# A change to a kernel

A Trainium2 kernel in raw Bass. Each change is traced through the code before it is run; then its result is given, and at the end why.

## The inputs

From the reference program:

~~~python
D_MODEL = 1024
BATCH = 1
SEQ = 256
DEPTH = 2
CTX_LEN = 256
GRID_W = 64
CONV_DIM = 512
CONV_K = 31
NA_HEADS = 8
HEAD_DIM = 64
NA_DIM = NA_HEADS * HEAD_DIM
NA_KH_MAX = 8
NA_KW = 16
ROPE_THETA = 10000.0
FFN_DIM = 2816
FFN_CONV_K = 3
N_BRANCH = 2
EPS = 1e-6
GLU_END = 2 * CONV_DIM
QKV_END = GLU_END + 3 * NA_DIM
IN_DIM = QKV_END + N_BRANCH * D_MODEL
N_MIXERS = 2
SB_HEADS = 16
SB_HEAD_DIM = D_MODEL // SB_HEADS
Q_BLOCK = 128
D_RNN = (D_MODEL * 5) // 4
LRU_BLOCKS = 10
LRU_BLOCK_W = D_RNN // LRU_BLOCKS
CONV_W = 4
LRU_C = 8.0
D_FF = ((8 * D_MODEL // 3 + 127) // 128) * 128
N_SUB = 3
MACARON_W = 0.5
N_SB_LAYERS = (DEPTH + 1) // 2
N_LRU_LAYERS = DEPTH // 2
_drawn_inputs = setup_inputs
def setup_inputs(seed=0):
    out = dict(first_inputs(seed))
    for name, value in second_inputs(seed + 1).items():
        if name != "x":
            out[name + "_2"] = value
    return out
def setup_inputs(seed=0):
    import zlib
    import numpy as np
    out = dict(_drawn_inputs(seed))
    spreads = {}
    factors = {'norm1_g': 8.0,
     'conv_dw_b': 6.096,
     'conv_ln_g': 8.0,
     'conv_ln_b': 8.0,
     'na_rpb': 8.0,
     'norm2_g': 5.443,
     'ffn_dw_b': 4.849,
     'lru_b_r_2': 7.524,
     'lru_b_i_2': 3.331,
     'final_norm_g_2': 2.803}
    for name, (base, spread) in spreads.items():
        noise = np.random.default_rng([zlib.crc32(name.encode()), seed]).standard_normal(out[name].shape)
        drawn = base * np.exp(spread * noise) if base else spread * noise
        out[name] = jnp.asarray(drawn.astype(out[name].dtype))
    for name, factor in factors.items():
        out[name] = (out[name] * factor).astype(out[name].dtype)
    return out
~~~

## The kernel

This version passes the check below. Parts that the changes do not touch are left out, as marked.

~~~python
from contextlib import ExitStack
from dataclasses import dataclass
import numpy as np
import concourse.bass as bass
from concourse import mybir
P = 128
D = 1024
T = 256
DC = D // P
GRID_W = 64
CONV_C, CONV_K = 4, 31
PAD = CONV_K // 2
UW = T + 2 * PAD + 2
HD = 64
NA_H, NA_C = 8, 4
SB_H = 16
FC = 22
FA = 12
RC = 10
LRU_SLAB = (3, 2)
# ... lines 21 to 27 stand in the diff
EPS = 1e-6
N_MOD_A, N_MOD_B = 6 * D // 256, 9 * D // 256
N_MOD = 2 * N_MOD_A + 2 * N_MOD_B
N_FIRST = 8
N_DOUBLE = N_MOD_A + 9
SERIES = 10
# ... lines 34 to 38 left out
RADD = bass.bass_isa.ReduceOp.add
AXX = mybir.AxisListType.X
def param_columns():
    at, n = {}, 0
# ... lines 43 to 50 left out
        at[name] = (n, k)
        n += k
    return at, n
PCOL, NPARAM = param_columns()
TCOL = {"ident": (0, 128), "ones": (128, 128), "ntri": (256, 128), "nones": (384, 128), "cos": (512, 256),
# ... lines 56 to 75 left out
def build(nc, a):
# ... lines 77 to 81 left out
    def norm(x, kind, l, v, need, dest="h"):
# ... lines 83 to 102 left out
    def ffn_b(l, f, sub, mods=1):
# ... lines 104 to 136 left out
    of_kind, seen, before, n_h, n_bias, had_x = {}, {}, None, 0, 0, False
# ... lines 138 to 185 left out
    with ExitStack() as ctx:
        def sb(name, shape, dt=F32):
            return ctx.enter_context(nc.sbuf_tensor(name, shape, dt))
        def sem(name):
            return ctx.enter_context(nc.semaphore(name))
# ... lines 191 to 198 left out
        e_hi, e_lo = e_both[:, 0], e_both[:, 1]
        e_plain = nc.alloc_sbuf_tensor_at("e_plain", [P, 2, FC, T], F32, offset=e_at)
# ... lines 201 to 206 left out
        small = sb("small", [P, 8, RC])
        arena = sb("arena", [P, 11392])
        bias = sb("bias", [P, 2, 2, 256])
        idle = sb("idle", [P, T], F32R)
        masks = bias[:].rearrange("p a b c -> p (a b c)")[:, 0:NMASK]
        def view(at, *shape):
            n = int(np.prod(shape))
            v = arena[:, at:at + n]
# ... lines 215 to 219 left out
        dst = {"q": view(0, NA_C, T), "k": view(1024, NA_C, T), "kc": view(3072, NA_C, T),
               "v": view(2048, 2, 512), "vc": view(4096, 2, 512),
               "sbq": view(0, DC, T), "sbk": view(2048, DC, T), "sbv": view(4096, 2, D)}
        u_pad = view(5120, CONV_C, UW)
        cy = view(5120 + CONV_C * UW, CONV_C, T)
        free0 = 5120 + CONV_C * (UW + T)
        att_p = view(free0, 2, 2, 512)
        att_pt = view(free0 + 2048, 2, 4, T)
# ... lines 228 to 234 stand in the diff
        nrm = view(2048, 4, T)
        sb_z = view(6144, 2, 3, 384)
        l_gate, l_x, l_r = (view(RC * T * k, RC, T) for k in range(3))
        l_i, l_t = e_plain[:, 0, RC:2 * RC, :], e_plain[:, 1, RC:2 * RC, :]
        assert free0 + 4096 <= 11392 and 3 * RC * T <= 11392 and 6144 + 2304 <= 11392
        mod_first = [e_plain[:, e, DC * k:DC * (k + 1), :].rearrange("p a b -> p (a b)")
                     .rearrange("p (c k) -> p c k", c=2) for e in range(2) for k in range(2)] \
            + [view(9216, 2, D), modraw[:]]
        unused = res["x"][:, 0:4, :].rearrange("p a b -> p (a b)")
# ... lines 244 to 249 stand in the diff
        def pview(name, k):
            at, n = PCOL[name]
            return par[:, at:at + n].rearrange("p (c k) -> p c k", k=k)
        def table(name):
            at, n = TCOL[name]
            return tab[:, at:at + n]
        raw_in = [[sem(f"raw_in{p}{f}") for f in range(2)] for p in range(2)]
        hi_ready, lo_ready = sem("hi_ready"), sem("lo_ready")
        half_done = sem("half_done")
        setup_in = [sem(f"setup_in{k}") for k in range(4)]
        first_in = [sem(f"first_in{k}") for k in range(N_FIRST)]
        mod_in = [sem("mod_in0"), sem("mod_in1")]
        mod_done, mod_ctx_done = sem("mod_done"), sem("mod_ctx_done")
        vec_in = [sem(f"vec_in{k}") for k in range(3)]
        c_ready, masks_in, eps_set = sem("c_ready"), sem("masks_in"), sem("eps_set")
        dve_chain, act_chain = sem("dve_chain"), sem("act_chain")
        updated = sem("updated")
        sq_ready, sq_added, sum_ready, log_ready, std_ready = (
            sem(k) for k in ("sq_ready", "sq_added", "sum_ready", "log_ready", "std_ready"))
        norm_ready, hn_hi, hn_lo = sem("norm_ready"), sem("hn_hi"), sem("hn_lo")
        norm_out = sem("norm_out")
        glu_sig, glu_mul = sem("glu_sig"), sem("glu_mul")
        q_copied, r_copied, q_roped, v_copied = (sem(k) for k in ("q_copied", "r_copied", "q_roped", "v_copied"))
        conv_tap = sem("conv_tap")
        ln_sum, ln_centred, ln_sq, ln_var, ln_ms, ln_std = (sem(f"ln_{k}") for k in
# ... lines 275 to 281 stand in the diff
        up_lin, up_tap, up_silu, up_mul, up_hi, up_lo = (sem(f"up_{k}") for k in
                                                         ("lin", "tap", "silu", "mul", "hi", "lo"))
        upb_silu, upb_mul, upb_hi, upb_lo = (sem(f"upb_{k}") for k in ("silu", "mul", "hi", "lo"))
        st_z, st_ln, st_sp, st_r, st_v, st_w, st_o, st_hi, st_lo = (
            sem(f"st_{k}") for k in ("z", "ln", "sp", "r", "v", "w", "o", "hi", "lo"))
        lin_lin, lin_tap, lin_hi, lin_lo = (sem(f"lin_{k}") for k in ("lin", "tap", "hi", "lo"))
        lru_gates, lru_exp, lru_sq, lru_root, lru_y, lru_hi, lru_lo = (
            sem(f"lru_{k}") for k in ("gates", "exp", "sq", "root", "y", "hi", "lo"))
        stored, idle_set = sem("stored"), sem("idle_set")
        block = ctx.enter_context(nc.Block())
        def sweep(eng, s, body):
            n = s.bodies
# ... lines 294 to 301 left out
        def following(s, b, p, last):
            if p == 0:
                return s, b, 1
            if last:
                return (s.nxt, 0, 0) if s.nxt is not None else None
            return s, b + 1, 0
        def after_next(s, b, p, last):
            if last:
                return (s.nxt, 0, p) if s.nxt is not None else None
            return s, b + 1, p
        def prepare(split, s, b, p, last):
            split(following(s, b, p, last), 1)
            split(after_next(s, b, p, last), 0)
        def late(n):
            return after_next(n["before"], n["before"].bodies - 1, 1, True)
        def gate_chunks(b, p):
            at = sum(LRU_SLAB) * b + sum(LRU_SLAB[:p])
# ... lines 319 to 322 left out
        def wait_up(eng, s, value):
            if not isinstance(value, int) or value > 0:
                eng.wait_ge(s, value)
        @block.sync
        def _(sp):
# ... lines 328 to 350 left out
            for what, s in plan:
                if what == "norm" and s["kind"] == "fa":
                    sp.wait_ge(att_max, NA_H * n_attn)
# ... lines 354 to 383 left out
        def _(act):
            chain = [0]
            def link(ins):
                chain[0] += 1
                ins.then_inc(act_chain, 1)
                act.wait_ge(act_chain, chain[0])
            def split_hi(nx, f):
                if nx is None:
                    return
                s, b, p = nx
                g, w = s.g0 + 2 * b + p, s.width[p] // 2
                act.wait_ge(raw_in[p][f], 16 * (s.g0 // 2) + 16 + 16 * b)
                wait_up(act, half_done, 2 * g - 3 + f)
                nc.scalar.activation(w_hi[:, p, HALF * f:HALF * f + w], raw[:, p, HALF * f:HALF * f + w], ACT.Copy)\
                    .then_inc(hi_ready, 1)
# ... lines 399 to 404 left out
            nc.scalar.activation(small[:, 1, :], small[:, 0, :], ACT.Exp, scale=-1.0).then_inc(c_ready, 1)
            for g, f in ((0, 0), (0, 1), (1, 0)):
                split_hi((first, 0, g), f)
            def do_norm(n):
# ... lines 409 to 429 left out
                nc.scalar.activation(nrm[:, 1, :], nrm[:, 2, :], ACT.Exp, scale=-0.5).then_inc(std_ready, 1)
# ... lines 431 to 437 left out
            def do_glu(s):
                def body(b, is_first, last):
                    for p in range(2):
                        g, e = s.g0 + 2 * b + p, s.e0 + 2 * b + p
                        prepare(split_hi, s, b, p, last)
                        act.wait_ge(half_done, 2 * g + 2)
                        wait_up(act, glu_mul, e - 1)
                        nc.scalar.activation(scr[:, p, 0, :], pb[p][:, 1, 0:T], ACT.Sigmoid).then_inc(glu_sig, 1)
                sweep(act, s, body)
            def do_q(s):
                r = s.arg
                def body(b, is_first, last):
                    for p in range(2):
# ... lines 451 to 453 left out
                        act.wait_ge(half_done, 2 * g + 2)
# ... lines 455 to 457 left out
                        else:
                            o = dst[r["dst"]][:, j:j + 2, :]
                        nc.scalar.activation(o, pb[p][:, :, 0:T], ACT.Copy, scale=r["scale"])\
                            .then_inc(r_copied if r["rope"] else q_copied, 1)
                sweep(act, s, body)
            def do_v(s):
                def body(b, is_first, last):
                    for p in range(2):
                        g = s.g0 + 2 * b + p
                        j = 256 * (2 * b + p)
                        prepare(split_hi, s, b, p, last)
                        act.wait_ge(half_done, 2 * g + 2)
                        nc.scalar.activation(dst[s.arg["dst"]][:, :, j:j + 256], pb[p][:, :, 0:T], ACT.Copy)\
# ... lines 471 to 513 stand in the diff
                            act.wait_ge(ln_centred, 2 * i + k + 1)
                            nc.scalar.activation(ln_y[:, 2 * k:2 * k + 2, :], cy[:, 2 * k:2 * k + 2, :], ACT.Square)\
                                .then_inc(ln_sq, 1)
                    if h == LN_AT + 1:
                        act.wait_ge(ln_ms, i + 1)
                        link(nc.scalar.activation(ln_r[:, 2, :], ln_r[:, 0, :], ACT.Ln))
                        nc.scalar.activation(ln_r[:, 1, :], ln_r[:, 2, :], ACT.Exp, scale=-0.5).then_inc(ln_std, 1)
                for k in range(CONV_C):
                    act.wait_ge(ln_scaled, CONV_C * i + k + 1)
                    link(nc.scalar.activation(ln_y[:, k, :], cy[:, k, :], ACT.Silu, bias=pcol(f"ln_b{l}", k),
                                              scale=pcol(f"ln_g{l}", k)))
                    nc.scalar.activation(e_hi[:, k, :], ln_y[:, k, :], ACT.Copy).then_inc(ln_hi, 1)
                for f in range(4):
                    nc.scalar.activation(gates[:, :, 2 * f:2 * f + 2, :], gates[:, :, 2 * f:2 * f + 2, :],
                                         ACT.Sigmoid).then_inc(gm_sig, 1)
            def do_merge(s):
                def body(b, is_first, last):
                    for p in range(2):
                        prepare(split_hi, s, b, p, last)
                        for f in range(2):
                            k = 2 * (2 * b + p) + f
                            act.wait_ge(gm_sum, 2 * s.e0 + k + 1)
                            nc.scalar.activation(e_hi[:, 8 + k, :], scr2[:, 0, f, :], ACT.Copy).then_inc(gm_hi, 1)
# ... lines 537 to 558 left out
            def do_upa(s):
                l = s.arg["l"]
                taps, fb = pview(f"ffn_w{l}", 3), pview(f"ffn_b{l}", 1)
                def step(b, p, last, has_tail):
# ... lines 563 to 568 left out
                    act.wait_ge(half_done, 2 * g + 2)
                    wait_up(act, up_lo, e - 1)
                    nc.scalar.activation(scr[:, p, 0, :], pb[p][:, 0, 0:T], ACT.Identity,
                                         bias=fb[:, j, :], scale=taps[:, j, 1:2])
                    nc.scalar.activation(scr[:, p, 1, :], pb[p][:, 1, 0:T], ACT.Identity,
                                         bias=fb[:, FC + j, :], scale=taps[:, FC + j, 1:2]).then_inc(up_lin, 1)
                    if has_tail:
                        act.wait_ge(up_mul, e)
                        nc.scalar.activation(e_hi[:, j - 1, :], scr[:, 1 - p, 0, :], ACT.Copy).then_inc(up_hi, 1)
# ... lines 578 to 585 left out
                nc.scalar.activation(e_hi[:, FC - 1, :], scr[:, 1, 0, :], ACT.Copy).then_inc(up_hi, 1)
            def do_upb(s):
                def step(b, p, last, has_tail):
# ... lines 589 to 591 left out
                    if has_tail:
                        act.wait_ge(upb_mul, e)
                        nc.scalar.activation(e_hi[:, j - 1, :], scr[:, 1 - p, 1, :], ACT.Copy).then_inc(upb_hi, 1)
                    act.wait_ge(half_done, 2 * g + 2)
                    nc.scalar.activation(scr[:, p, 0, :], pb[p][:, 0, 0:T], ACT.Silu).then_inc(upb_silu, 1)
# ... lines 597 to 601 left out
                nc.scalar.activation(e_hi[:, FC - 1, :], scr[:, 1, 1, :], ACT.Copy).then_inc(upb_hi, 1)
            def do_stick(n):
                act.preload_act_table_set("natural_log_exp_and_others")
                for h in range(SB_H + 2):
                    if h < SB_H:
# ... lines 607 to 613 left out
                        nc.scalar.activation(w, w, ACT.Ln, bias=1.0).then_inc(st_ln, 1)
                    if 1 <= h <= SB_H:
                        k = h - 1
                        act.wait_ge(st_v, k + 1)
                        nc.scalar.activation(sb_z[:, k % 2, 2, :], sb_z[:, k % 2, 1, :], ACT.Exp).then_inc(st_w, 1)
                    if h >= 2:
# ... lines 620 to 622 left out
                        nc.scalar.activation(e_hi[r:r + HD, k // 2, :], ps_o[r:r + HD, k % 2, 0:T],
                                             ACT.Copy).then_inc(st_hi, 1)
            def do_lin(s):
                w = pview("lru_w", 4)
                def step(b, p, last, has_tail):
# ... lines 628 to 630 left out
                    act.wait_ge(half_done, 2 * g + 2)
                    nc.scalar.activation(l_gate[:, j, :], pb[p][:, 0, 0:T], ACT.Gelu_apprx_tanh)
                    nc.scalar.activation(l_x[:, j, :], pb[p][:, 1, 0:T], ACT.Identity,
                                         bias=pview("lru_b", 1)[:, j, :], scale=w[:, j, 3:4]).then_inc(lin_lin, 1)
# ... lines 635 to 686 left out
        def _(dve):
            chain = [0]
            def link(ins):
                chain[0] += 1
                ins.then_inc(dve_chain, 1)
                dve.wait_ge(dve_chain, chain[0])
            def split_lo(nx, f):
                if nx is None:
                    return
                s, b, p = nx
                g, w = s.g0 + 2 * b + p, s.width[p] // 2
                at = slice(HALF * f, HALF * f + w)
                dve.wait_ge(hi_ready, 2 * g + f + 1)
                nc.vector.tensor_tensor(w_lo[:, p, at], raw[:, p, HALF * f:HALF * f + w], w_hi[:, p, at].bitcast(F32),
                                        ALU.subtract).then_inc(lo_ready, 1)
# ... lines 702 to 711 left out
            def mods(s, b, p):
                if s is first and b == 0:
                    for m in range(2 + 3 * p, 5 + 3 * p):
                        columns(m, mod_first[m % 6], 0, 0, True)
                    if p == 1:
                        one_mod(s.m0, s.m0)
                    return
                if s.mods == 2:
                    one_mod(s.m0 + 2 * b + p, s.m0)
                if s.mods == 1:
                    one_mod(s.m0 + b, s.m0, (p,))
            def one_mod(m, m0, halves=(0, 1)):
                at = m if isinstance(m, int) else m0
# ... lines 725 to 754 left out
            nc.vector.memset(small[:, 0, :], EPS).then_inc(eps_set, 1)
# ... lines 756 to 779 left out
            def do_norm(n):
# ... lines 781 to 804 left out
                for k in range(DC):
                    dve.wait_ge(hn_hi, DC * n["ih"] + k + 1)
                    nc.vector.scalar_tensor_tensor(out=h_lo[:, k, :], in0=nsq[:, k, :], scalar=cols[:, 1, k:k + 1],
                                                   in1=h_hi[:, k, :].bitcast(F32), op0=ALU.add,
                                                   op1=ALU.subtract).then_inc(hn_lo, 1)
# ... lines 810 to 823 left out
            def conv_piece(l, k0, i):
                n0, n1 = CONV_AT[k0:k0 + 2]
                w = pview(f"conv_w{l}", CONV_K)
                base = conv_n * i
                if k0 == 0:
                    dve.wait_ge(glu_mul, 4 * (i + 1))
                for n in range(n0, n1):
                    t, j = n // CONV_C, n % CONV_C
                    o, u = cy[:, j, :], u_pad[:, j, t:t + T]
                    if t == 0:
                        ins = nc.vector.tensor_scalar(o, u, w[:, j, 0:1], pcol(f"conv_b{l}", j), ALU.mult, ALU.add)
                    else:
                        dve.wait_ge(conv_tap, base + n - CONV_C + 1)
                        ins = nc.vector.scalar_tensor_tensor(out=o, in0=u, scalar=w[:, j, t:t + 1], in1=o,
                                                             op0=ALU.mult, op1=ALU.add)
                    ins.then_inc(conv_tap, 1)
            conv_i = [0]
            def do_q(s):
                r = s.arg
                def body(b, is_first, last):
                    for p in range(2):
                        j = 2 * (2 * b + p)
                        prepare(split_lo, s, b, p, last)
                        if r["rope"]:
# ... lines 848 to 853 left out
                            nc.vector.tensor_tensor(o, o, q_sw, ALU.add).then_inc(q_roped, 1)
# ... lines 855 to 858 left out
            def do_v(s):
                def body(b, is_first, last):
                    for p in range(2):
                        prepare(split_lo, s, b, p, last)
                        if s.arg["conv"]:
                            conv_piece(s.arg["conv"][0], s.arg["conv"][1] + p, conv_i[0])
                        mods(s, b, p)
                sweep(dve, s, body)
                if s.arg["conv"]:
                    conv_i[0] += 1
            def do_gate(s):
                n_ = s.arg
                i, l, is_ctx = n_["i"], n_["l"], n_["ctx"]
                a0, keys, width = NA_H * i, 256 if is_ctx else 512, CONV_C * P
# ... lines 873 to 912 stand in the diff
                        link(nc.vector.tensor_scalar(ln_r[:, 4, :], ps_o[:, 0, T:2 * T], 1.0 / width, None, ALU.mult))
                        mean = ln_r[:, 4:5, :].broadcast_to([P, 2, T])
                        for k in range(2):
                            nc.vector.tensor_tensor(cy[:, 2 * k:2 * k + 2, :], cy[:, 2 * k:2 * k + 2, :], mean,
                                                    ALU.subtract).then_inc(ln_centred, 1)
                    if h == LN_AT + 1:
                        dve.wait_ge(ln_var, i + 1)
                        nc.vector.tensor_scalar(ln_r[:, 0, :], ps_o[:, 1, T:2 * T], 1.0 / width, EPS, ALU.mult, ALU.add)\
                            .then_inc(ln_ms, 1)
                    if h == LN_AT + 2:
                        dve.wait_ge(ln_std, i + 1)
                        dve.wait_ge(ln_centred, 2 * (i + 1))
                        newton_rsqrt(ln_r[:, 0, :], ln_r[:, 1, :], ln_r[:, 2, :], ln_r[:, 3, :])
# ... lines 926 to 933 stand in the diff
                        .then_inc(ln_lo, 1)
            def do_merge(s):
                def body(b, is_first, last):
                    for p in range(2):
                        j = 2 * b + p
                        g = s.g0 + j
                        prepare(split_lo, s, b, p, last)
                        for f in range(2):
                            k = 2 * j + f
                            dve.wait_ge(half_done, 2 * g + f + 1)
                            dve.wait_ge(gm_sig, s.e0 + j + 1)
                            wait_up(dve, gm_hi, 2 * s.e0 + k - 1)
                            nc.vector.tensor_tensor(scr[:, f, :, :], pb[p][:, f, :].rearrange("p (c t) -> p c t", c=2),
                                                    gates[:, :, k, :], ALU.mult).then_inc(gm_mul, 1)
# ... lines 948 to 950 left out
                        for f in range(2):
                            k = 2 * j + f
                            dve.wait_ge(gm_hi, 2 * s.e0 + k + 1)
                            nc.vector.tensor_tensor(e_lo[:, 8 + k, :], scr2[:, 0, f, :], e_hi[:, 8 + k, :].bitcast(F32),
                                                    ALU.subtract).then_inc(gm_lo, 1)
                        mods(s, b, p)
                sweep(dve, s, body)
            def gate_columns(r, x0):
                half = r.get("half")
# ... lines 960 to 963 left out
            def add_squares(s, k):
                dve.wait_ge(sq_ready, DC * s.norm_i + k + 1)
                wait_up(dve, sq_added, ADDS * s.fused_i + k - 1)
                nc.vector.tensor_tensor(nsq[:, 0, :], nsq[:, 0, :], nsq[:, k, :], ALU.add).then_inc(sq_added, 1)
            def do_out(s):
# ... lines 969 to 971 left out
                def body(b, is_first, last):
                    for p in range(2):
# ... lines 974 to 984 left out
                        dve.wait_ge(half_done, 2 * g + 2)
                        for q in range(2):
                            k = 2 * (2 * b + p) + q
                            nc.vector.scalar_tensor_tensor(out=x[:, k, :], in0=pb[p][:, q, 0:T],
                                                           scalar=cols[:, 2, k:k + 1], in1=x[:, k, :],
                                                           op0=ALU.mult, op1=ALU.add).then_inc(updated, 1)
                        mods(s, b, p)
                sweep(dve, s, body)
            def do_down(s):
# ... lines 994 to 997 left out
                gate = cols[:, 2, :].unsqueeze(2)
                def body(b, is_first, last):
                    for p in range(2):
# ... lines 1001 to 1007 left out
                        dve.wait_ge(half_done, 2 * (s.g0 + j) + 2)
# ... lines 1009 to 1099 left out
            def do_lin(s):
# ... lines 1101 to 1105 left out
                def step(b, p, last, has_tail):
# ... lines 1107 to 1109 left out
                    for k in range(1, 4):
                        if k > 1:
                            dve.wait_ge(lin_tap, 3 * j + k - 1)
                        nc.vector.scalar_tensor_tensor(out=l_x[:, j, k:T], in0=pb[p][:, 1, 0:T - k],
                                                       scalar=w[:, j, 3 - k:4 - k], in1=l_x[:, j, k:T],
                                                       op0=ALU.mult, op1=ALU.add).then_inc(lin_tap, 1)
# ... lines 1116 to 1124 left out
            def lru_square(j):
                dve.wait_ge(lru_exp, j + 1)
                link(nc.vector.tensor_tensor(l_x[:, j, :], l_r[:, j, :], l_r[:, j, :], ALU.mult))
                nc.vector.scalar_tensor_tensor(out=l_t[:, j, :], in0=l_x[:, j, :], scalar=1.0, in1=l_t[:, j, :],
                                               op0=ALU.add, op1=ALU.mult).then_inc(lru_sq, 1)
            def lru_scan(f):
                part = LRU_PARTS[f]
                at = slice(part.start, part.stop)
                dve.wait_ge(lru_root, f + 1)
                link(nc.vector.tensor_tensor(l_i[:, at, :], l_i[:, at, :], l_t[:, at, :], ALU.mult))
                for j in part:
                    ins = nc.vector.tensor_tensor_scan(l_x[:, j, :], l_r[:, j, :], l_i[:, j, :], 0.0,
# ... lines 1137 to 1175 left out
        def _(pe):
# ... lines 1177 to 1186 left out
            def freed(s, b, p):
                j = 2 * b + p
                return {"glu": lambda: (glu_mul, s.e0 + j + 1), "q": lambda: (q_copied, s.e0 + j + 1),
                        "qr": lambda: (r_copied, s.e0 + j + 1), "v": lambda: (v_copied, s.e0 + j + 1),
                        "gate": lambda: (gate_copied, s.e0 + j + 1), "merge": lambda: (gm_mul, 2 * (s.e0 + j + 1)),
                        "out": lambda: (updated, s.x0 + 2 * j + 2), "down": lambda: (updated, s.x0 + j + 1),
                        "upa": lambda: (up_tap, 4 * (s.e0 + j + 1)), "upb": lambda: (upb_mul, s.e0 + j + 1),
                        "lin": lambda: (lin_tap, 3 * (j + 1)), "lgate": lambda: (lru_gates, gate_chunks(b, p).stop)}[s.kind]()
            def chunks(s, b, p, f):
# ... lines 1196 to 1198 left out
                if s.kind == "out":
                    at = 8 if s.arg["kind"] == "a" else 0
                    return [(e_hi[:, at + k, :], e_lo[:, at + k, :]) for k in range(DC)]
                if s.kind == "down":
                    at, n = FA if part == 1 else 0, s.kc // 2
# ... lines 1204 to 1222 left out
            for what, s in plan:
                if what == "slabs":
                    gm_done[id(s)] = 2 * had.get("merge", 0)
                    up_done[id(s)] = had.get("upa" if isinstance(s.arg, dict) and s.arg.get("kind") == "a" else "upb",
                                             0) - FC
                    had[s.kind] = s.e0 + 2 * s.bodies
                    prior[id(s)] = before
                    before = s
            def free_banks(s, b, p, is_first):
                if not is_first:
# ... lines 1233 to 1239 stand in the diff
                if s.kind == "v":
                    for k in range(4 * f, 4 * f + 4):
                        for t in range(2):
                            x = [h[:, k, t * P:(t + 1) * P] for h in (h_hi, h_lo)]
                            w = [v[:, p, 256 * k:256 * (k + 1)] for v in (w_hi, w_lo)]
                            ins = mm3(pb[p][:, t, 0:256], x, w, k == 0, k == DC - 1)
                else:
                    xs = chunks(s, b, p, f)
                    n, one = len(xs), s.kind == "down"
                    for k, x in enumerate(xs):
                        if is_first and p == 0 and f == 0:
                            if s.kind == "merge" and k == 4:
                                pe.wait_ge(att_lo, NA_H * (s.e0 // 4 + 1))
                            if s.kind == "out" and s.arg["kind"] == "a":
                                pe.wait_ge(gm_lo, gm_done[id(s)] - DC + k + 1)
                        if s is after_lru and is_first and p == 0:
                            pe.wait_ge(lru_lo, n * f + k + 1)
                        c = HALF * f + P * k
                        if s.kind == "merge":
                            o, start, stop = pb[p][:, f, T * (k // 4):T * (k // 4 + 1)], k % 4 == 0, k % 4 == 3
# ... lines 1260 to 1266 stand in the diff
                        ins = mm3(o, (w_hi[:, p, c:c + P], w_lo[:, p, c:c + P]), x, start, stop)
                ins.then_inc(half_done, 1)
            def slab_after_norm(s):
                ih = s.after["ih"]
                pe.wait_ge(lo_ready, 2 * s.g0 + 2)
                for k in range(DC):
                    pe.wait_ge(hn_hi, DC * ih + k + 1)
                    for f in range(2):
                        c = HALF * f + P * k
                        nc.tensor.matmul(pb[0][:, f, 0:T], w_hi[:, 0, c:c + P], h_hi[:, k, :], start=k == 0, stop=False)
                        nc.tensor.matmul(pb[0][:, f, 0:T], w_lo[:, 0, c:c + P], h_hi[:, k, :], start=False, stop=False)
                for k in range(DC):
                    pe.wait_ge(hn_lo, DC * ih + k + 1)
                    for f in range(2):
                        c = HALF * f + P * k
                        ins = nc.tensor.matmul(pb[0][:, f, 0:T], w_hi[:, 0, c:c + P], h_lo[:, k, :], start=False,
                                               stop=k == DC - 1)
                        if k == DC - 1:
                            ins.then_inc(half_done, 1)
# ... lines 1286 to 1296 left out
            def do_norm(n):
                if n["fused"]:
# ... lines 1299 to 1301 left out
                    ins = sum_squares(n["i"], DC - 1, False, True)
                else:
                    for k in range(DC):
                        ins = sum_squares(n["i"], k, k == 0, k == DC - 1)
                ins.then_inc(sum_ready, 1)
                if n["dest"] != "y":
                    for k in range(IDLE_MM):
                        nc.tensor.matmul(ps_o[:, 1, 0:T], idle[:, 0:P], idle[:], start=True, stop=True)
            def do_gate(s):
                n_ = s.arg
                i, is_ctx, a0 = n_["i"], n_["ctx"], NA_H * n_["i"]
                nk = 2 if is_ctx else 4
                pe.wait_ge(q_copied, n_["had"]["q"])
                if not is_ctx:
# ... lines 1316 to 1343 stand in the diff
                        for k in range(CONV_C):
                            ins = nc.tensor.matmul(ps_o[:, 0, T:2 * T], ones, cy[:, k, :], start=k == 0,
                                                   stop=k == CONV_C - 1)
                        ins.then_inc(ln_sum, 1)
                    if h == LN_AT + 1:
                        for k in range(CONV_C):
                            pe.wait_ge(ln_sq, 2 * i + k // 2 + 1)
# ... lines 1351 to 1369 stand in the diff
                for h in range(SB_H + 2):
                    if h < SB_H:
                        wait_up(pe, st_sp, 3 * (h - 1))
                        c, r = h // 2, HD * (h % 2)
                        q, k_ = dst["sbq"][r:r + HD, c, :], dst["sbk"][r:r + HD, c, :]
                        nc.tensor.matmul(pb[0][:, h % 2, 0:256], k_[:, 0:P], q, start=True, stop=True)
                        nc.tensor.matmul(pb[0][:, h % 2, 256:384], k_[:, P:T], q[:, P:T], start=True, stop=True)\
                            .then_inc(st_z, 1)
                    if 1 <= h <= SB_H:
# ... lines 1379 to 1381 left out
                        w, o = sb_z[:, k % 2, 0, :], pb[1][:, k % 2, :]
                        nc.tensor.matmul(o[:, 256:384], table("ntri"), w[:, 256:384], start=True, stop=True)
                        nc.tensor.matmul(o[:, 0:128], table("ntri"), w[:, 0:128], start=True, stop=True)
# ... lines 1385 to 1423 left out
def _tables():
    t = np.zeros((P, NTAB), np.float32)
    def put(name, v):
        at, n = TCOL[name]
# ... lines 1428 to 1433 left out
    half = HD // 2
# ... lines 1435 to 1448 left out
    row, col = t // GRID_W, t % GRID_W
# ... lines 1450 to 1455 left out
def arrays_of(i):
    a = {"x": _fmajor(i["x"][0]), "ctx": _fmajor(i["ctx"][0])}
    par = np.zeros((P, NPARAM), np.float32)
    def put(name, v):
        at, n = PCOL[name]
        par[:, at:at + n] = v
    mod, bias = [], []
# ... lines 1463 to 1503 left out
    for p, at in enumerate((slice(0, LRU_SLAB[0]), slice(LRU_SLAB[0], None))):
# ... lines 1505 to 1527 left out
~~~

## The check

Each version is built for the chip and then run in the instruction-level simulator with its race detector on. The run must end, and the outputs must be finite and agree with the reference within bounds. A version can fail by a data race, a semaphore race, a deadlock, NaN or inf, wrong values, a read of memory that it has not written, or a refusal by the build. The simulator fills memory that was never written with NaN and refuses most reads of bytes that still belong to an earlier tile.

## Change 1, to the kernel above

~~~diff
--- before.py
+++ after.py
@@ -21,7 +21,7 @@
 LRU_PARTS = (range(0, 6), range(6, RC))
 SLAB = 16 * P
 CONV_SLAB = 10
-CONV_AT = np.cumsum([0] + [CONV_SLAB] * 6 + [8] + [8, 3] * 4 + [8]).tolist() + [CONV_K * CONV_C]
+CONV_AT = np.cumsum([0] + [CONV_SLAB] * 6 + [8] + [3, 8] * 4 + [8]).tolist() + [CONV_K * CONV_C]
 ADDS = DC - 3
 LN_AT = 6
 HALF = SLAB // 2
@@ -228,7 +228,6 @@
         gates = e_plain[:, :, 8:16, :]
         ln_y = e_plain[:, 0, 16:20, :]
         ln_r = e_plain[:, 1, 16:21, :]
-        diag = e_plain[:, 0, 20:22, :].rearrange("p a (t q) -> p a t q", t=2)
         scr = view(free0, 2, 2, T)
         scr2 = view(free0 + 1024, 2, 2, T)
         nsq = view(0, DC, T)
@@ -244,6 +243,7 @@
         pb = [ctx.enter_context(nc.psum_tensor(f"bank_pair{k}", [P, 2, 512], F32)) for k in range(2)]
         ps_t = ctx.enter_context(nc.psum_tensor("ps_t", [P, 2, 512], F32))
         ps_o = ctx.enter_context(nc.psum_tensor("ps_o", [P, 2, 512], F32))
+        ps_gate, ps_s = pb
         def pcol(name, k=0, n=1):
             at = PCOL[name][0] + k
             return par[:, at:at + n]
@@ -275,7 +275,8 @@
                                                             ("sum", "centred", "sq", "var", "ms", "std"))
         ln_scaled, ln_hi, ln_lo = sem("ln_scaled"), sem("ln_hi"), sem("ln_lo")
         bias_in = [sem("bias_in0"), sem("bias_in1")]
-        att_s, att_max, att_exp, att_diag = sem("att_s"), sem("att_max"), sem("att_exp"), sem("att_diag")
+        att_s, att_sum, att_cc, att_max, att_exp, att_inv, att_norm = (sem(f"att_{k}") for k in ("s", "sum", "cc", "max", "exp", "inv",
+                                                                                           "norm"))
         att_t, att_tc, att_o, att_hi, att_lo = (sem(f"att_{k}") for k in ("t", "tc", "o", "hi", "lo"))
         gate_copied = sem("gate_copied")
         gm_sig, gm_mul, gm_sum, gm_hi, gm_lo = (sem(f"gm_{k}") for k in ("sig", "mul", "sum", "hi", "lo"))
@@ -471,43 +472,64 @@
                             .then_inc(v_copied, 1)
                 sweep(act, s, body)
             def load_bias(l, hd):
-                nc.scalar.dma_start(bias[:, hd % 2, :, :], a["rel_bias"][l, hd]).then_inc(bias_in[hd % 2], 16)
+                c, t = hd // 2, hd % 2
+                nc.scalar.dma_start(bias[:, t, :, :], a["rel_bias"][l, 2 * c:2 * c + 2, :, t, :]
+                                    .rearrange("h p k -> p h k")).then_inc(bias_in[t], 16)
             def do_gate(s):
                 n = s.arg
                 i, l, is_ctx = n["i"], n["l"], n["ctx"]
                 a0, keys = NA_H * i, 256 if is_ctx else 512
                 act.preload_act_table_set("natural_log_exp_and_others")
+                def gate_copy(j):
+                    act.wait_ge(half_done, 2 * (s.g0 + j) + 2)
+                    nc.scalar.activation(gates[:, :, j, :], ps_gate[:, j % 2, :].rearrange("p (c t) -> p c t", c=2),
+                                         ACT.Copy).then_inc(gate_copied, 1)
                 if not is_ctx:
                     wait_up(act, att_max, a0)
                     load_bias(l, 0)
                     load_bias(l, 1)
                 for h in range(NA_H + 2):
                     if h < NA_H:
+                        if h >= 1:
+                            gate_copy(h - 1)
+                        at = (h // 2, h % 2, h // 2 == s.bodies - 1)
+                        split_hi(following(s, *at), 1)
+                        if not is_ctx:
+                            act.wait_ge(att_sum, NA_H * n["n_bias"] + h + 1)
+                            wait_up(act, att_t, a0 + h - 1)
+                            nc.scalar.activation(att_p[:, h % 2, :, 256:512], ps_s[:, :, 256:512], ACT.Copy)\
+                                .then_inc(att_cc, 1)
                         act.wait_ge(att_max, a0 + h + 1)
                         if not is_ctx and h + 2 < NA_H:
                             load_bias(l, h + 2)
+                        if is_ctx:
+                            wait_up(act, att_t, a0 + h - 1)
                         for t in range(2):
-                            ins = nc.scalar.activation(att_p[:, h % 2, t, 0:keys], att_p[:, h % 2, t, 0:keys], ACT.Exp,
+                            scores = ps_s[:, t, 0:keys] if is_ctx else att_p[:, h % 2, t, :]
+                            ins = nc.scalar.activation(att_p[:, h % 2, t, 0:keys], scores, ACT.Exp,
                                                        bias=small[:, 4 + h % 2, t:t + 1],
                                                        accum_out=small[:, 6 + h % 2, t:t + 1])
                         ins.then_inc(att_exp, 1)
+                        split_hi(after_next(s, *at), 0)
+                        act.wait_ge(att_inv, a0 + h + 1)
+                        for t in range(2):
+                            ins = nc.scalar.activation(att_p[:, h % 2, t, 0:keys], att_p[:, h % 2, t, 0:keys], ACT.Copy,
+                                                       scale=small[:, 6 + h % 2, 2 + t:3 + t])
+                        ins.then_inc(att_norm, 1)
+                    if h == NA_H:
+                        gate_copy(h - 1)
                     if 1 <= h <= NA_H:
-                        j, k = h - 1, h - 1
-                        prepare(split_hi, s, j // 2, j % 2, j // 2 == s.bodies - 1)
+                        k = h - 1
                         act.wait_ge(att_t, a0 + k + 1)
                         wait_up(act, att_o, a0 + k - 1)
                         nk = keys // P
                         nc.scalar.activation(
                             att_pt[:, k % 2, 0:nk, :].rearrange("p k (t q) -> p t k q", t=2),
                             ps_t[:, :, 0:keys].rearrange("p t (k q) -> p t k q", q=P), ACT.Copy).then_inc(att_tc, 1)
-                        act.wait_ge(half_done, 2 * (s.g0 + j) + 2)
-                        nc.scalar.activation(gates[:, :, j, :], pb[j % 2][:, 0, :].rearrange("p (c t) -> p c t", c=2),
-                                             ACT.Copy).then_inc(gate_copied, 1)
                     if h >= 2:
-                        k = h - 2
-                        r = HD * (k % 2)
-                        act.wait_ge(att_o, a0 + k + 1)
-                        nc.scalar.activation(e_hi[r:r + HD, CONV_C + k // 2, :], ps_o[r:r + HD, k % 2, 0:T],
+                        c, t = (h - 2) // 2, (h - 2) % 2
+                        act.wait_ge(att_o, a0 + h - 1)
+                        nc.scalar.activation(e_hi[:, CONV_C + c, P * t:P * (t + 1)], ps_o[:, t, 0:P],
                                              ACT.Copy).then_inc(att_hi, 1)
                     if h == LN_AT:
                         for k in range(2):
@@ -873,40 +895,36 @@
                 for h in range(NA_H + 2):
                     if h < NA_H:
                         dve.wait_ge(att_s, a0 + h + 1)
-                        wait_up(dve, att_t, a0 + h - 1)
-                        for t in range(2):
-                            if not is_ctx:
-                                if t == 0:
-                                    dve.wait_ge(bias_in[h % 2], 16 * (NA_H // 2 * n_["n_bias"] + h // 2 + 1))
-                                nc.vector.tensor_tensor(att_p[:, h % 2, t, 0:256], pb[t][:, 1, 0:256],
-                                                        bias[:, h % 2, t, :], ALU.add)
-                            ins = nc.vector.tensor_copy(att_p[:, h % 2, t, keys - 256:keys],
-                                                        pb[t][:, 1, keys - 256:keys])
-                        link(ins)
-                        link(nc.vector.tensor_reduce(small[:, 4 + h % 2, 2:4], att_p[:, h % 2, :, 0:keys], AXX, ALU.max))
+                        if is_ctx:
+                            scores = ps_s[:, :, 0:keys]
+                        else:
+                            wait_up(dve, att_t, a0 + h - 1)
+                            dve.wait_ge(bias_in[h % 2], 16 * (NA_H // 2 * n_["n_bias"] + h // 2 + 1))
+                            nc.vector.tensor_tensor(att_p[:, h % 2, :, 0:256], ps_s[:, :, 0:256], bias[:, h % 2, :, :],
+                                                    ALU.add).then_inc(att_sum, 1)
+                            scores = att_p[:, h % 2, :, :]
+                        if 1 <= h < LN_AT:
+                            conv_piece(l, 2 * h + 5, i)
+                        if not is_ctx:
+                            dve.wait_ge(att_sum, NA_H * n_["n_bias"] + h + 1)
+                            dve.wait_ge(att_cc, NA_H * n_["n_bias"] + h + 1)
+                        link(nc.vector.tensor_reduce(small[:, 4 + h % 2, 2:4], scores, AXX, ALU.max))
                         nc.vector.tensor_scalar(small[:, 4 + h % 2, 0:2], small[:, 4 + h % 2, 2:4], -1.0, None,
                                                 ALU.mult).then_inc(att_max, 1)
                     if h < LN_AT:
-                        conv_piece(l, max(2 * h + 5, 6), i)
-                    if 1 <= h <= NA_H:
-                        j = h - 1
-                        prepare(split_lo, s, j // 2, j % 2, j // 2 == s.bodies - 1)
+                        conv_piece(l, 2 * h + 6, i)
                     if h < NA_H:
+                        at = (h // 2, h % 2, h // 2 == s.bodies - 1)
+                        split_lo(following(s, *at), 1)
                         dve.wait_ge(att_exp, a0 + h + 1)
-                        link(nc.vector.reciprocal(small[:, 6 + h % 2, 2:4], small[:, 6 + h % 2, 0:2]))
-                        for t in range(2):
-                            ins = nc.vector.tensor_scalar(diag[:, h % 2, t, :], table("ident"),
-                                                          small[:, 6 + h % 2, 2 + t:3 + t], None, ALU.mult)
-                        ins.then_inc(att_diag, 1)
-                    if 1 <= h < LN_AT:
-                        conv_piece(l, 2 * h + 6, i)
+                        nc.vector.reciprocal(small[:, 6 + h % 2, 2:4], small[:, 6 + h % 2, 0:2]).then_inc(att_inv, 1)
+                        split_lo(after_next(s, *at), 0)
                     if h >= 2:
-                        k = h - 2
-                        r = HD * (k % 2)
-                        dve.wait_ge(att_hi, a0 + k + 1)
-                        nc.vector.tensor_tensor(e_lo[r:r + HD, CONV_C + k // 2, :], ps_o[r:r + HD, k % 2, 0:T],
-                                                e_hi[r:r + HD, CONV_C + k // 2, :].bitcast(F32), ALU.subtract)\
-                            .then_inc(att_lo, 1)
+                        c, t = (h - 2) // 2, (h - 2) % 2
+                        at = slice(P * t, P * (t + 1))
+                        dve.wait_ge(att_hi, a0 + h - 1)
+                        nc.vector.tensor_tensor(e_lo[:, CONV_C + c, at], ps_o[:, t, 0:P],
+                                                e_hi[:, CONV_C + c, at].bitcast(F32), ALU.subtract).then_inc(att_lo, 1)
                     if h == LN_AT:
                         dve.wait_ge(ln_sum, i + 1)
                         dve.wait_ge(conv_tap, conv_n * (i + 1))
@@ -926,8 +944,8 @@
                         for k in range(CONV_C):
                             nc.vector.tensor_tensor(cy[:, k, :], cy[:, k, :], ln_r[:, 3, :], ALU.mult)\
                                 .then_inc(ln_scaled, 1)
-                    if 1 <= h <= 2 * s.bodies:
-                        mods(s, (h - 1) // 2, (h - 1) % 2)
+                    if h < NA_H:
+                        mods(s, h // 2, h % 2)
                 for k in range(CONV_C):
                     dve.wait_ge(ln_hi, CONV_C * i + k + 1)
                     nc.vector.tensor_tensor(e_lo[:, k, :], ln_y[:, k, :], e_hi[:, k, :].bitcast(F32), ALU.subtract)\
@@ -1233,7 +1251,7 @@
                     pe.wait_ge(*freed(s, b - 1, p))
                 elif prior[id(s)] is not None:
                     q = prior[id(s)]
-                    pe.wait_ge(*freed(q, q.bodies - 1, p))
+                    pe.wait_ge(*freed(q, q.bodies - 1, 1 if q.kind == "gate" else p))
             def half(s, b, p, f, is_first):
                 g = s.g0 + 2 * b + p
                 pe.wait_ge(lo_ready, 2 * g + f + 1)
@@ -1260,7 +1278,7 @@
                         elif s.kind == "lgate":
                             o, start, stop = gate_sum(p, f, k), True, True
                         elif s.kind == "gate":
-                            o, start, stop = pb[p][:, 0, T * f:T * (f + 1)], k == 0, k == n - 1
+                            o, start, stop = ps_gate[:, p, T * f:T * (f + 1)], k == 0, k == n - 1
                         else:
                             o = pb[p][:, 0 if one else f, 0:T]
                             start, stop = k == 0 and not (one and f), k == n - 1 and not (one and not f)
@@ -1316,28 +1334,27 @@
                     pe.wait_ge(q_roped, n_["had"]["qr"])
                 pe.wait_ge(v_copied, n_["had"]["v"])
                 for h in range(NA_H + 2):
-                    j, k1, k2 = h - 1, h - 1, h - 2
-                    slab = 1 <= h <= NA_H
                     if h < NA_H:
-                        wait_up(pe, att_max, a0 + h)
-                        c, r = h // 2, HD * (h % 2)
-                        for t in range(2):
-                            q = dst["q"][r:r + HD, c, t * P:(t + 1) * P]
-                            keys = [dst["kc"]] if is_ctx else [dst["k"], dst["kc"]]
-                            for n_k, k_ in enumerate(keys):
-                                ins = nc.tensor.matmul(pb[t][:, 1, T * n_k:T * (n_k + 1)], q, k_[r:r + HD, c, :],
-                                                       start=True, stop=True)
+                        wait_up(pe, att_exp if is_ctx else att_max, a0 + h)
+                        c, t = h // 2, h % 2
+                        for n_k, name in enumerate(("kc",) if is_ctx else ("k", "kc")):
+                            for hd in range(2):
+                                r = HD * hd
+                                ins = nc.tensor.matmul(ps_s[:, hd, T * n_k:T * (n_k + 1)],
+                                                       dst["q"][r:r + HD, c, t * P:(t + 1) * P],
+                                                       dst[name][r:r + HD, c, :], start=True, stop=True)
                         ins.then_inc(att_s, 1)
-                    if slab:
-                        free_banks(s, j // 2, j % 2, j < 2)
-                        half(s, j // 2, j % 2, 0, j < 2)
-                        pe.wait_ge(att_diag, a0 + k1 + 1)
-                        wait_up(pe, att_tc, a0 + k1)
-                        for t in range(2):
+                        if h >= 2:
+                            free_banks(s, h // 2, h % 2, False)
+                        half(s, h // 2, h % 2, 0, h < 2)
+                    if 1 <= h <= NA_H:
+                        k = h - 1
+                        pe.wait_ge(att_norm, a0 + k + 1)
+                        wait_up(pe, att_tc, a0 + k)
+                        for hd in range(2):
                             for q in range(nk):
-                                ins = nc.tensor.matmul(ps_t[:, t, q * P:(q + 1) * P],
-                                                       att_p[:, k1 % 2, t, q * P:(q + 1) * P], diag[:, k1 % 2, t, :],
-                                                       start=True, stop=True)
+                                ins = nc.tensor.transpose(ps_t[:, hd, q * P:(q + 1) * P],
+                                                          att_p[:, k % 2, hd, q * P:(q + 1) * P], table("ident"))
                         ins.then_inc(att_t, 1)
                     if h == LN_AT:
                         pe.wait_ge(conv_tap, CONV_C * CONV_K * (i + 1))
@@ -1351,19 +1368,21 @@
                             ins = nc.tensor.matmul(ps_o[:, 1, T:2 * T], ones, ln_y[:, k, :], start=k == 0,
                                                    stop=k == CONV_C - 1)
                         ins.then_inc(ln_var, 1)
-                    if slab:
-                        half(s, j // 2, j % 2, 1, j < 2)
+                    if h < NA_H:
+                        half(s, h // 2, h % 2, 1, h < 2)
                     if h >= 2:
-                        c, r = k2 // 2, HD * (k2 % 2)
-                        pe.wait_ge(att_tc, a0 + k2 + 1)
-                        wait_up(pe, att_lo, a0 + k2 - 1)
+                        c, t = (h - 2) // 2, (h - 2) % 2
+                        pe.wait_ge(att_tc, a0 + h - 1)
+                        wait_up(pe, att_lo, a0 + h - 3)
                         for q in range(nk):
-                            v = (dst["vc"] if is_ctx else dst["v"])[:, q, HD * k2:HD * (k2 + 1)] if q < 2 else \
-                                dst["vc"][:, q - 2, HD * k2:HD * (k2 + 1)]
-                            ins = nc.tensor.matmul(ps_o[r:r + HD, k2 % 2, 0:T], v, att_pt[:, k2 % 2, q, :],
-                                                   start=q == 0, stop=q == nk - 1)
+                            for hd in range(2):
+                                at = slice(HD * (2 * c + hd), HD * (2 * c + hd + 1))
+                                v = dst["vc"][:, q, at] if is_ctx else \
+                                    (dst["v"][:, q, at] if q < 2 else dst["vc"][:, q - 2, at])
+                                ins = nc.tensor.matmul(ps_o[HD * hd:HD * (hd + 1), t, 0:P], v,
+                                                       att_pt[:, t, q, hd * P:(hd + 1) * P],
+                                                       start=q == 0, stop=q == nk - 1)
                         ins.then_inc(att_o, 1)
-                pe.wait_ge(att_max, a0 + NA_H)
             def do_stick(n):
                 pe.wait_ge(q_copied, n["had"]["q"])
                 pe.wait_ge(v_copied, n["had"]["v"])
~~~

### Trace

1. The hunks, in order.
- `CONV_AT`: pieces 7..14 become 3, 8, 3, 8 and so on; same total.
- `diag` removed; `ps_gate, ps_s = pb` names `pb[0]` and `pb[1]`.
- Semaphores: `att_diag` out; `att_sum`, `att_cc`, `att_inv`, `att_norm` in.
- `load_bias`: slot `t` takes two heads of one query tile.
- ScalarE `do_gate`: `gate_copy` from `ps_gate`, a copy of `ps_s[:, :, 256:512]` into `att_p`, Exp, a scaling Copy, and `e_hi` from `ps_o[:, t, 0:P]`.
- VectorE `do_gate`: bias add from `ps_s`, conv pieces, reciprocal, `e_lo`; `mods` moves one trip earlier.
- `free_banks`: after a gate sweep the wait is for `p = 1`.
- `half`: gate output goes to `ps_gate[:, p, ...]`.
- TensorE `do_gate`: scores into `ps_s[:, hd]`, transposes into `ps_t`, value matmuls into `ps_o[HD*hd:..., t, 0:P]`; the final `att_max` wait is removed.

2. Banks. Each PSUM tensor is `[P, 2, 512]` fp32, 2 KiB per middle index, so two banks. `ps_gate[:, p]` is bank p of `pb[0]`; `ps_s[:, hd]` is bank hd of `pb[1]`. Trip h now means head pair `c = h // 2`, query tile `t = h % 2`.

3. Conv pieces. The new list is 0, 10, ..., 60, 68, 71, 79, 82, 90, 93, 101, 104, 112, 120, 124, with pieces 0..16. Trip 0 runs piece 6, trips 1..5 run `2h+5` and `2h+6`: 7, 8 up to 15, 16. All are covered once and in order, ending at 124 = `CONV_K * CONV_C`.

4. Bias. With an array indexed [l, head, p, t, k], the old `[l, hd]` gave [p, t, k], matching `bias[:, slot]`. The new slice gives [h, p, k], rearranged to [P, 2, 256]. Call `hd = h` loads heads 2c, 2c+1, tile t, which matches the scores of trip h. Each slot gets four loads per call, so `16 * (4 n_bias + h // 2 + 1)` still counts right. The reload for h+2 follows `act.wait_ge(att_max, a0 + h + 1)`, which comes after the add of trip h through the `att_sum` wait before the reduce.

5. Score matmuls. `hd = 0` reads partitions 0..63 and writes bank 0; `hd = 1` reads 64..127 and writes bank 1. The Trainium skill, "PSUM — Partial Sum Buffer", forbids different row tiles in one bank at once; these use different banks, so that rule is met. Each matmul is a single start/stop group.

6. Do VectorE and ScalarE meet in the banks of `ps_s`, not ctx? The add reads columns 0:256 of both banks and increments `att_sum`. The ScalarE copy of 256:512 waits `att_sum >= 8 n_bias + h + 1`, so it follows. TensorE rewrites `ps_s` in trip h+1 after `att_max >= a0 + h + 1`, and the reduce before that increment waits both `att_sum` and `att_cc`. Both readers are done.

7. The ctx case. The reduce reads `ps_s[:, :, 0:256]`, is linked, then `att_max`; Exp reads the same banks after `att_max`; TensorE waits `att_exp >= a0 + h`. `att_exp` sits on the second Exp, and ScalarE's queue is strict FIFO. One reader at a time.

8. `att_p[:, h % 2]`. Writers in trip h (add, copy, ctx Exp) wait `att_t >= a0 + h - 1`, the transposes of trip h-2. Exp follows `att_max`. The scaling Copy waits `att_inv`, which VectorE raises after `att_exp`, so the same-engine read after write passes through a semaphore. The transposes wait `att_norm`. Slot `small[:, 6 + h % 2, 2:4]` is rewritten at h+2 after `att_exp` of h+2, issued on ScalarE later than the Copy of h; VectorE also waited `att_t >= a0+h+1` or reaches it through Exp's wait.

9. Transposes: fp32 in, fp32 PSUM out, `ident` from the tables, shapes [128, 128]. Bank hd holds head hd. `wait_up(pe, att_tc, a0 + k)` frees `ps_t`. The copy maps the middle index to columns `hd*P` of `att_pt[:, k % 2, q]`, which the value matmul reads with slot `t = (h-2) % 2`. Indices agree.

10. Value matmuls. Two groups are open in bank t, on partitions 0..63 and 64..127. The same PSUM page states that a start clears bits only in the quadrants written and that groups in different quadrants of a bank are independent. Both contract over 128 rows, so they are column tiles. Each group is issued whole within its trip, so the layer-norm starts at h = 6, 7 fall between groups. Partition `HD*hd + d` of chunk c is head 2c+hd, as before. `att_lo >= a0 + h - 3` frees bank t from k-2.

11. Layer-norm sums share banks of `ps_o`. At h = 6 VectorE runs `e_lo` for k = 4 (bank 0), then reads the mean in bank 0. The next TensorE write to bank 0 is k = 6 at h = 8, after `att_tc` of k = 6; k = 6's `att_tc` copy is in ScalarE trip 7, after trip 6's `ln_centred` waits. Ordered. Bank 1 at h = 7: k = 7 is written at h = 9 after `att_tc` in ScalarE trip 8, after the `ln_ms` wait. Bank parity per k is unchanged.

12. `ps_gate` bank reuse inside the sweep. Slab j writes bank j % 2; `gate_copy(j)` waits `half_done >= 2(g0+j)+2`; for h >= 2 `free_banks` waits `gate_copied >= e0 + h - 1`, slab h-2. For h = 0, 1 `free_banks` is no longer called. The prior sweep's readers of `pb[0]` and `pb[1]` are covered if it is of kind q or v: `pe.wait_ge(q_copied, ...)` and `pe.wait_ge(v_copied, n_["had"]["v"])` precede the loop. The plan and `had` are left out; `do_v` closing the conv count points to v as the sweep before.

13. Removed `pe.wait_ge(att_max, a0 + NA_H)`. The transposes of k = 7 wait `att_norm >= a0 + 8`, which follows `att_max`, `att_exp` and `att_cc` of trip 7. The next sweep waits `freed(q, 3, 1)` = `gate_copied >= e0 + 8`, freeing both `pb[0]` banks.

14. Deadlock, trip h. `prepare` of slab h does `following` half 1, then `after_next` half 0. Half (h, 0) needs `lo_ready >= 2g + 1`, made in trip h-2; half (h, 1) needs `2g + 2`, made in trip h-1. ScalarE trip h: `gate_copy(h-1)` needs TensorE trip h-1's second half, which needs `att_norm` of h-2 and `lo_ready` from VectorE trip h-2. `split_hi(following, 1)` waits `half_done >= 2(g+1) - 2 = 2g`, already met. VectorE's `split_lo` comes before its `att_exp` wait and needs only that `hi_ready`. `split_hi(after_next, 0)` waits `2(g+2) - 3 = 2g + 1`, half (h, 0), which TensorE issues right after the scores. `att_t >= a0+k+1` in ScalarE trip h follows its own `att_norm` of h-1. The value matmul at h needs `att_tc` of h-2, from ScalarE trip h-1. `att_o >= a0+h-1` in ScalarE trip h needs half (h, 1), fed in trip h-1. No cycle appears for h = 0, 4, 9. The body of `one_mod` is left out.

15. Weighing. No fault certain on the printed lines was found. The riskiest new access is the gate write to `pb[0]` at h = 0, 1 without `free_banks`, closed by `pe.wait_ge(v_copied, n_["had"]["v"])`; next is the shared read of `ps_s`, closed by the `att_sum` wait. A race in the omitted lines remains possible. The forecast is a pass.

Verdict before the run: it passes the check (chance of passing: 72 in 100).

### Result

The version passed the check. It also gave the right result on a Trainium2 chip.

## Why change 1 passed

A near version failed with a data race:

~~~text
PsumBankConflict: PSUM bank conflict (core 0): PE WRITE(bank_pair1) and the earlier PE WRITE(bank_pair1) both use PSUM bank 2, partitions 0-31, and nothing orders them: the earlier instruction is PE instruction #3504 and engine PE is only synchronized with PE instructions through #3503. PSUM collision: two Tensor Engine matmuls from different row tiles (stationary operands at SBUF partitions 0 and 64, tiling mode 64x128) write the same PSUM bank quadrant (partitions 0-127 and 0-127) without ordering. The PE array runs different row tiles of one tiling mode concurrently; on trn2 this is NRT error 1004 (PSUM_COLLISION) at 4 or more fp32 columns per matmul and silently wrong sums at 1-2 columns [cut]
~~~

From that version to this one (the hunks that bear on the fault; 4 others are left out):

~~~diff
--- before.py
+++ after.py
@@ -276,5 +276,6 @@
         ln_scaled, ln_hi, ln_lo = sem("ln_scaled"), sem("ln_hi"), sem("ln_lo")
         bias_in = [sem("bias_in0"), sem("bias_in1")]
-        att_s, att_cc, att_max, att_exp, att_inv, att_norm = (sem(f"att_{k}") for k in ("s", "cc", "max", "exp", "inv", "norm"))
+        att_s, att_sum, att_cc, att_max, att_exp, att_inv, att_norm = (sem(f"att_{k}") for k in ("s", "sum", "cc", "max", "exp", "inv",
+                                                                                           "norm"))
         att_t, att_tc, att_o, att_hi, att_lo = (sem(f"att_{k}") for k in ("t", "tc", "o", "hi", "lo"))
         gate_copied = sem("gate_copied")
@@ -490,15 +491,13 @@
                 for h in range(NA_H + 2):
                     if h < NA_H:
-                        if not is_ctx:
-                            act.wait_ge(att_s, a0 + h + 1)
-                            wait_up(act, att_t, a0 + h - 1)
-                            nc.scalar.activation(att_p[:, h % 2, :, 256:512],
-                                                 ps_s[:, 1, :].rearrange("p (h k) -> p h k", h=2), ACT.Copy)\
-                                .then_inc(att_cc, 1)
-                    if 1 <= h <= NA_H:
-                        gate_copy(h - 1)
-                    if h < NA_H:
+                        if h >= 1:
+                            gate_copy(h - 1)
                         at = (h // 2, h % 2, h // 2 == s.bodies - 1)
                         split_hi(following(s, *at), 1)
+                        if not is_ctx:
+                            act.wait_ge(att_sum, NA_H * n["n_bias"] + h + 1)
+                            wait_up(act, att_t, a0 + h - 1)
+                            nc.scalar.activation(att_p[:, h % 2, :, 256:512], ps_s[:, :, 256:512], ACT.Copy)\
+                                .then_inc(att_cc, 1)
                         act.wait_ge(att_max, a0 + h + 1)
                         if not is_ctx and h + 2 < NA_H:
@@ -900,8 +901,11 @@
                             wait_up(dve, att_t, a0 + h - 1)
                             dve.wait_ge(bias_in[h % 2], 16 * (NA_H // 2 * n_["n_bias"] + h // 2 + 1))
-                            link(nc.vector.tensor_tensor(att_p[:, h % 2, :, 0:256],
-                                                         ps_s[:, 0, :].rearrange("p (h k) -> p h k", h=2),
-                                                         bias[:, h % 2, :, :], ALU.add))
+                            nc.vector.tensor_tensor(att_p[:, h % 2, :, 0:256], ps_s[:, :, 0:256], bias[:, h % 2, :, :],
+                                                    ALU.add).then_inc(att_sum, 1)
                             scores = att_p[:, h % 2, :, :]
+                        if 1 <= h < LN_AT:
+                            conv_piece(l, 2 * h + 5, i)
+                        if not is_ctx:
+                            dve.wait_ge(att_sum, NA_H * n_["n_bias"] + h + 1)
                             dve.wait_ge(att_cc, NA_H * n_["n_bias"] + h + 1)
                         link(nc.vector.tensor_reduce(small[:, 4 + h % 2, 2:4], scores, AXX, ALU.max))
@@ -1336,13 +1338,10 @@
                         wait_up(pe, att_exp if is_ctx else att_max, a0 + h)
                         c, t = h // 2, h % 2
-                        if is_ctx:
-                            parts = [(0, "kc", ps_s[:, 0, 0:T]), (1, "kc", ps_s[:, 1, 0:T])]
-                        else:
-                            parts = [(hd, name, ps_s[:, int(name == "kc"), T * hd:T * (hd + 1)])
-                                     for hd, name in ((0, "k"), (1, "kc"), (1, "k"), (0, "kc"))]
-                        for hd, name, o in parts:
-                            r = HD * hd
-                            ins = nc.tensor.matmul(o, dst["q"][r:r + HD, c, t * P:(t + 1) * P],
-                                                   dst[name][r:r + HD, c, :], start=True, stop=True)
+                        for n_k, name in enumerate(("kc",) if is_ctx else ("k", "kc")):
+                            for hd in range(2):
+                                r = HD * hd
+                                ins = nc.tensor.matmul(ps_s[:, hd, T * n_k:T * (n_k + 1)],
+                                                       dst["q"][r:r + HD, c, t * P:(t + 1) * P],
+                                                       dst[name][r:r + HD, c, :], start=True, stop=True)
                         ins.then_inc(att_s, 1)
                         if h >= 2:
~~~

The easiest place to break is the four score matmuls. Each trip now handles two heads: `r = HD * hd` takes `dst["q"]` from partitions 0..63 or 64..127, which are two row tiles. The rule, stated by the Trainium skill ("PSUM — Partial Sum Buffer") and by the message alike: different row tiles of one tiling mode must not write the same PSUM bank quadrant without ordering, and TensorE program order does not supply it. The output `ps_s[:, hd, T * n_k:T * (n_k + 1)]` keeps it: the bank index is the head, so each bank of `bank_pair1` has one row tile.

The near version indexed the bank by key set, `ps_s[:, int(name == "kc"), T * hd:T * (hd + 1)]`. Its order `(0, "k"), (1, "kc"), (1, "k"), (0, "kc")` puts heads 0 and 1 into each bank with one matmul between and no wait. The message reports that: stationary operands at partitions 0 and 64, one bank of `bank_pair1`; #3504 is likely the `(0, "k")` matmul, the later one `(1, "k")`.

The head-per-bank layout makes both readers touch both banks: VectorE reads `ps_s[:, :, 0:256]`, ScalarE `ps_s[:, :, 256:512]`. `act.wait_ge(att_sum, NA_H * n["n_bias"] + h + 1)` orders them; without it a bank collision is expected (not run).

The trace in hindsight. Step 5 decided it, with step 6 closing the shared read. Steps 4 (layout of `rel_bias`), 12 (the plan, `had`) and 14 (`one_mod`) rested on left-out lines or a guess. The pass with the race detector on settles those doubts for this run. Step 15 ranked the gate write riskiest; the near version's run points to the score matmuls.

To carry over. When a change packs matmuls whose operands start at different partitions (0 and 64 here) into shared PSUM, check that no bank quadrant is written by different row tiles of one tiling mode without ordering, then check that its ScalarE and VectorE readers are ordered by a semaphore.
